# A change to a kernel

A Trainium2 kernel in Tile. Each change is traced through the code before it is run; then its result is given, and at the end why.

## The inputs

From the reference program:

~~~python
D_MODEL = 2048
BATCH = 1
SEQ = 256
DEPTH = 2
GRID_W = 64
HEAD_DIM = 128
NA_HEADS = D_MODEL // HEAD_DIM
NA_WIN_ROWS = 8
NA_WIN_COLS = 16
DIL_GROUPS = ((128, 1), (512, 4), (2048, 16))
DIL_HEADS = 8
ROPE_THETA = 500000.0
ROPE_DIM = HEAD_DIM // 4
D_FF = 4 * D_MODEL
N_MIXERS = 2
BLOCK_Q = 128
EPS = 1e-6
NEG = -1e30
kernel_name = "hybrid_natten_dilated_encoder"
_drawn_inputs = setup_inputs
def setup_inputs(seed: int = 0) -> dict:
    key = jax.random.key(seed)
    ks = jax.random.split(key, 16)
    f32 = jnp.float32
    G = len(DIL_GROUPS)
    def w(k, shape, fan_in):
        return jax.random.normal(k, shape, f32) * (fan_in ** -0.5)
    def gain(k):
        return 1.0 + 0.02 * jax.random.normal(k, (D_MODEL,), f32)
    return {
        "x": jax.random.normal(ks[0], (BATCH, SEQ, D_MODEL), f32),
        "na_norm": gain(ks[1]),
        "na_wqkv": w(ks[2], (D_MODEL, 3 * NA_HEADS * HEAD_DIM), D_MODEL),
        "na_rpb": 0.1 * jax.random.normal(ks[3], (NA_HEADS, 2 * NA_WIN_ROWS - 1, 2 * NA_WIN_COLS - 1), f32),
        "na_wo": w(ks[4], (NA_HEADS * HEAD_DIM, D_MODEL), NA_HEADS * HEAD_DIM),
        "ffn0_norm": gain(ks[5]),
        "ffn0_w1": w(ks[6], (D_MODEL, D_FF), D_MODEL),
        "ffn0_w2": w(ks[7], (D_FF, D_MODEL), D_FF),
        "dil_norm": gain(ks[8]),
        "dil_wqkv": w(ks[9], (D_MODEL, G * 3 * DIL_HEADS * HEAD_DIM), D_MODEL),
        "dil_wo": w(ks[10], (DIL_HEADS * HEAD_DIM, D_MODEL), DIL_HEADS * HEAD_DIM),
        "ffn1_norm": gain(ks[11]),
        "ffn1_w1": w(ks[12], (D_MODEL, D_FF), D_MODEL),
        "ffn1_w2": w(ks[13], (D_FF, D_MODEL), D_FF),
        "final_norm": gain(ks[14]),
    }
def setup_inputs(seed=0):
    import zlib
    import numpy as np
    out = dict(_drawn_inputs(seed))
    spreads = {}
    factors = {'na_norm': 7.214,
     'na_rpb': 2.717,
     'ffn0_norm': 2.935,
     'dil_norm': 8.0,
     'ffn1_norm': 12.824,
     'final_norm': 7.816}
    for name, (base, spread) in spreads.items():
        noise = np.random.default_rng([zlib.crc32(name.encode()), seed]).standard_normal(out[name].shape)
        drawn = base * np.exp(spread * noise) if base else spread * noise
        out[name] = __import__('jax').numpy.asarray(drawn.astype(out[name].dtype))
    for name, factor in factors.items():
        out[name] = (out[name] * factor).astype(out[name].dtype)
    return out
~~~

## The kernel

This version passes the check below. Parts that the changes do not touch are left out, as marked.

~~~python
from contextlib import ExitStack
import concourse.bass as bass
import concourse.tile as tile
from concourse import mybir
from concourse.masks import make_identity
from concourse._compat import with_exitstack
F32 = mybir.dt.float32
F32R = mybir.dt.float32r
AF = mybir.ActivationFunctionType
ALU = mybir.AluOpType
AX = mybir.AxisListType
P = 128
T = 256
# ... lines 14 to 29 left out
        self.after = [[] for _ in range(4)]
# ... lines 31 to 35 left out
def tile_encoder(ctx: ExitStack, tc: tile.TileContext, ins, out):
# ... lines 37 to 39 left out
    opool = ctx.enter_context(tc.tile_pool(name="opool", bufs=4))
    wpool = ctx.enter_context(tc.tile_pool(name="wpool", bufs=3))
    hlpool = ctx.enter_context(tc.tile_pool(name="hlpool", bufs=4))
    small = ctx.enter_context(tc.tile_pool(name="small", bufs=4))
# ... lines 44 to 66 left out
    part = Part()
    part.begin("first")
    def scratch(shape, name):
        if part.name == "first":
            return part.pool.tile(shape, F32, name=name, tag="sums", bufs=1)
        if part.name[0] == "f":
            return part.pool.tile(shape, F32, name=name, tag="h", bufs=2)
        return part.pool.tile(shape, F32, name=name, tag="p", bufs=5 + (part.name == "attention"))
    class Banks:
        pair, single = 2, 1
        spare, order = [], None
        def acc(self):
            self.pair, self.order = (self.pair + 1) % 3, None
            return banks[:, 2 * self.pair:2 * self.pair + 2, :]
# ... lines 81 to 109 left out
    def prep(i, n):
# ... lines 111 to 115 left out
        elif n in (1, 3):
# ... lines 117 to 120 left out
            part = s.w[:, 2 * u:2 * u + 2, :]
            split(hi, lo, part)
    def prep_x(s, n):
        w = s.w
        if n == 0:
            t = s.sums = part.pool.tile([P, 3, 512], F32, name="sums", tag="sums", bufs=1)
# ... lines 127 to 129 left out
        elif n == 1:
# ... lines 131 to 134 left out
            s.hs = part.pool.tile([P, 3, 512], F32R, name="hs", tag="hs", bufs=2)
            nc.scalar.copy(s.hs, s.sums)
        elif n == 2:
            ls = part.pool.tile([P, 3, 512], F32R, name="ls", tag="ls", bufs=2)
            subtract(nc.vector, ls, s.sums, s.hs.bitcast(F32))
# ... lines 140 to 153 left out
    def gemm_cols(w, col, xT, nk, done):
        acc = {}
        made = []
# ... lines 157 to 180 left out
        for j in range(2):
            def ev(j=j):
                b = part.pool.tile([P, 2, T], F32, name="b", tag="b", bufs=2)
                nc.scalar.copy(b, acc[j][:, :, T:])
                z = part.pool.tile([P, 2, T], F32, name="z", tag="z", bufs=2)
# ... lines 186 to 193 left out
    def gemm_rows(w, col, xT, ks, acc, first_k, last_k):
        made = []
        for k in ks:
            def quarter(s, a, k=k):
                if k == first_k and a == 0:
                    pair = ps.acc()
                    for tb in range(2):
                        acc[tb] = pair[:, tb, :]
# ... lines 202 to 208 left out
    def sum_banks():
        first = ps.order is None
        if first:
            l = ps.pair
            a, b = (l + 1) % 3, (l + 2) % 3
            ps.order = [2 * a, 2 * a + 1, 2 * b, 2 * b + 1, 6, 7, 2 * l, 2 * l + 1]
        order, ps.order = ps.order, ps.order[4:] + ps.order[:4]
        ps.spare = order[6:] + order[4:6] if first else order[4:]
        if now["i"] == 0:
            ps.spare = 2 * ps.spare
        ps.taken = {q: order[n] for n, q in enumerate(("2", "4", "S", "3", "1", "6", "7", "5"))}
        return ps.taken
    QUARTERS = (0, 0), (1, 0), (1, 1), (0, 1)
    STD = {(0, 0): "2", (0, 1): "3", (1, 0): "4", (1, 1): "S"}
    def gemm_pair(w, cols, A, sums_of, order, finish, split_end=False, soon=False, negated=False):
        made, q = [], {}
        first_x = [n for n, o in enumerate(order) if o[0] == "x"]
        touched = set()
        def left(pair, which):
            t, u = A[pair // 2], 2 * (pair % 2)
            if pair in sums_of and which in sums_of[pair]:
                return sums_of[pair][which]
            a, ts_ = {"A11": (0, 0), "A12": (1, 0), "S1": (0, 1), "A21": (0, 1), "A22": (1, 1)}[which]
            return [t[:, u + a, h, ts_ * P:(ts_ + 1) * P] for h in range(2)]
        def product(bank, a, b, last):
            if not q:
                q.update({k: banks[:, n, :] for k, n in sum_banks().items()})
            three(q[bank], a, b, bank not in touched, last)
# ... lines 237 to 239 left out
        for n, (kind, pair) in enumerate(order):
            k, u = pair // 2, pair % 2
            loads = [(w[k, cols[c]].rearrange("p (a n) -> p a n", n=512)[:, 2 * u:2 * u + 2, :],
                      2 - 2 * c, 4 - 2 * c) for c in (0, 1)]
            if kind == "x":
                def quarter(s, m, pair=pair, n=n):
                    for bank, a, b in X[2 * m:2 * m + 2]:
                        product(bank, left(pair, a), (s.hi[b], s.lo[b]), n == first_x[-1] and bank in "1567")
            else:
                def quarter(s, m, pair=pair, n=n):
                    tb, c = QUARTERS[m]
                    for kk in range(2):
                        b = 2 * (1 - c) + kk
                        a = (("A11", "A12"), ("A21", "A22"))[tb][kk]
                        product(STD[tb, c], left(pair, a), (s.hi[b], s.lo[b]), n == len(order) - 1 and kk == 1)
            s = Step(kind, loads, quarter)
            s.even = pair % 2 == 0
            steps.append(s)
            made.append(s)
        if split_end:
            ends = made[-2:]
            for e, s in enumerate(ends):
                def quarter(s, m, e=e):
                    tb, c = (e, m // 2) if split_end == "rows" else (m // 2, e)
                    m %= 2
                    pair = order[len(order) - 2 + m][1]
                    for kk in range(2):
                        b = 2 * (1 - c) + kk
                        a = (("A11", "A12"), ("A21", "A22"))[tb][kk]
                        product(STD[tb, c], left(pair, a), (ends[m].hi[b], ends[m].lo[b]), m == 1 and kk == 1)
                s.quarters = quarter
        if made[0] is steps[0]:
            for n in range(2):
                def arriving(s, m, pair=order[n][1]):
# ... lines 274 to 277 left out
                    xs = [(q[STD[tb, c]], left(pair, (("A11", "A12"), ("A21", "A22"))[tb][kk])) for tb in range(2)]
# ... lines 279 to 285 left out
        def begin(m):
            if m == 0:
                C = q["C"] = part.pool.tile([P, 4, 512], F32, name="C", tag="C")
# ... lines 289 to 302 left out
    def last_sum(q, tb, c, out):
        C, own = q["C"][:, 2 * tb + c, :], q[STD[tb, c]]
        if (tb, c) == (1, 0):
            subtract(nc.vector, out, own, C)
        else:
            add(nc.vector, out, C, own)
    class Norm:
        def __init__(self, n, perm, pairs=(), kept=()):
            self.n, self.perm, self.kept, self.own = n, perm, kept, None
            self.many = len(kept) > 1
            self.pairs, self.sums = pairs, {}
# ... lines 314 to 320 left out
        def transposes(self, c, half, which=(0, 1)):
            if 0 in which:
                self.tp = ps.misc()
            for a in which:
                kt = 4 * c + 2 * half + a
                for tb in range(2):
                    nc.tensor.transpose(self.tp[:, a, tb * P:(tb + 1) * P], x[:, tb, kt * P:(kt + 1) * P], ident)
        def parts(self, c, half, halves=(0, 1)):
# ... lines 329 to 331 left out
            if 2 * c + half in self.pairs:
                pair = 2 * c + half
                raw = blocks()
                for a in range(2):
                    k = 4 * c + 2 * half + a
                    src, dst = self.tp[:, a, :], raw[:, 3 + 2 * a:5 + 2 * a, :].rearrange("p u t -> p (u t)")
# ... lines 338 to 341 left out
                if self.many or pair in self.kept:
                    own_parts(raw, xT, half)
                    if pair in self.kept:
                        i = pair if self.n == 0 else now["i"] + (1 if self.many and pair != self.kept[-1] else 3)
                        steps[i].after[0].append(lambda: differences(raw))
                        steps[i].after[2].append(lambda: self.keep(pair, raw))
                    return
                t = part.pool.tile([P, 2, 3, P], F32R, name="xs", tag="xs", bufs=3)
                self.sums[pair] = sums_and_parts(raw, xT, half, t)
                return
            for which, a in [(which, 2 * half + a) for which in ("hi", "lo") for a in halves]:
# ... lines 353 to 370 left out
        def keep(self, pair, raw):
            if self.own is None:
                self.own = part.pool.tile([P, 2, 4, P], F32R, name="xk", tag="xk")
            if self.many:
                three = part.pool.tile([P, 2, 3, P], F32R, name="xs", tag="xs", bufs=len(self.kept))
                own = self.own[:, :, pair % 4, :]
            else:
                three, own = self.own[:, :, :3, :], self.own[:, :, 3, :]
            sum_parts(raw, three, own)
            self.sums[pair] = named(three, own)
# ... lines 381 to 412 left out
    def blocks():
        return part.pool.tile([P, 7, P], F32, name="h", tag="h", bufs=4 if part.name == "first" else 2)
    def ends(t, half):
        return [t[:, 2 * half:2 * half + 2, h, :].rearrange("p a (u t) -> p a u t", u=2) for h in range(2)]
    def whole(b):
        return b[:, 3:7, :].rearrange("p (a u) t -> p a u t", u=2)
    def own_parts(b, t, half):
        hi, lo = ends(t, half)
        nc.scalar.copy(hi, whole(b))
        subtract(nc.vector, lo, whole(b), hi.bitcast(F32))
    def differences(b):
        subtract(nc.vector, b[:, 0:5:4, :], b[:, 3:5, :], b[:, 4:7:2, :])
        subtract(nc.vector, b[:, 1, :], b[:, 3, :], b[:, 4, :])
        subtract(nc.vector, b[:, 2, :], b[:, 5, :], b[:, 1, :])
    def sum_parts(b, sums, kept):
        both = (sums, b[:, 0:3, :]), (kept, b[:, 4, :])
        for to, src in both:
            nc.scalar.copy(to[:, 0], src)
        for to, src in both:
            subtract(nc.vector, to[:, 1], src, to[:, 0].bitcast(F32))
    def named(sums, kept=None):
        names = {name: [sums[:, h, n, :] for h in range(2)] for n, name in enumerate(("S3", "S2", "S4"))}
        if kept is not None:
            names["S1"] = [kept[:, h, :] for h in range(2)]
        return names
    def sums_and_parts(b, t, half, sums):
        differences(b)
        hi, lo = ends(t, half)
        nc.scalar.copy(hi, whole(b))
        nc.scalar.copy(sums[:, 0], b[:, 0:3, :])
        subtract(nc.vector, lo, whole(b), hi.bitcast(F32))
        subtract(nc.vector, sums[:, 1], b[:, 0:3, :], sums[:, 0].bitcast(F32))
        return named(sums)
# ... lines 446 to 475 left out
    def at(i, pe=None, post=None, quarter=1):
# ... lines 477 to 480 left out
    def pending_norm(get, bc):
        def chunk_done(step, c, delay=0, late=0):
            i = steps.index(step)
            for half in range(2):
                at(i + 1 + delay, lambda half=half: get().transposes(c, half), lambda half=half: get().parts(c, half),
                   quarter=1 + half + late)
# ... lines 487 to 501 left out
    class NaHeads:
        def __init__(self, c):
            self.c = c
        def load_bias(self, h):
            if h == 0:
                self.bias = part.pool.tile([P, 4, 6, GRID_W], F32, name="bias", tag="bias", bufs=2)
# ... lines 508 to 515 left out
        def qk(self, which):
            t = [part.pool.tile([P, 4, T], F32R, name="qk", tag="mid", bufs=9) for _ in range(2)]
# ... lines 518 to 533 left out
        def s1_post(self, h):
            p = part.pool.tile([P, 2, T], F32, name="p", tag="p", bufs=6)
# ... lines 536 to 550 left out
        def s2_post(self, h):
            t = [part.pool.tile([P, 2, T], F32R, name="pT", tag="p", bufs=6) for _ in range(2)]
# ... lines 553 to 559 left out
                three(o[:, 0, :], [vo[self.c][:, h, i, kt * P:(kt + 1) * P] for i in range(2)],
                      [t[:, kt, :] for t in pT], kt == 0, kt == 1)
        def s3_post(self, h):
            t = vo[self.c]
            split(t[:, h, 0, :], t[:, h, 1, :], self.o[:, 0, :])
    def softmax_top(p):
        m = small.tile([P, 2], F32, name="m", tag="m")
        nc.vector.tensor_reduce(out=m, in_=p, op=ALU.max, axis=AX.X, negate=True)
        return m
    def softmax_rest(p, m):
        z = small.tile([P, 2], F32, name="sum", tag="sum")
        for tb in range(2):
            nc.scalar.activation(p[:, tb, :], p[:, tb, :], AF.Exp, bias=m[:, tb:tb + 1],
                                 accum_out=z[:, tb:tb + 1])
        nc.vector.reciprocal(z, z)
        for tb in range(2):
            nc.vector.tensor_scalar(out=p[:, tb, :], in0=p[:, tb, :], scalar1=z[:, tb:tb + 1], scalar2=None,
                                    op0=ALU.mult)
    wqkv = ins["na_wqkv"]
    NA_TASKS = ("s1", 0), ("s1", 1), ("s1", 2), ("s2", 0), ("s1", 3), ("s2", 1), ("s3", 0), ("s2", 2), \
        ("s3", 1), ("s2", 3), ("s3", 2), ("s3", 3)
    def head_values(made, q, cp):
        def high(tb, n, src):
            if vo[2 * cp + n] is None:
                vo[2 * cp + n] = opool.tile([P, 4, 2, T], F32R, name="vo", tag="o")
            nc.scalar.activation(vo[2 * cp + n][:, :, 0, tb * P:(tb + 1) * P], src.rearrange("p (h d) -> p h d", d=P),
                                 AF.Copy, scale=n0.r[:, tb:tb + 1])
        def low(tb, n, src):
            hi, lo = [vo[2 * cp + n][:, :, i, tb * P:(tb + 1) * P] for i in range(2)]
            nc.vector.scalar_tensor_tensor(out=lo, in0=src.rearrange("p (h d) -> p h d", d=P),
                                           scalar=n0.r[:, tb:tb + 1], in1=hi.bitcast(F32),
                                           op0=ALU.mult, op1=ALU.subtract)
        i = steps.index(made[-1]) + cp
        for m, (tb, n) in enumerate(QUARTERS):
            if cp:
                made[-1].after[m].append(lambda tb=tb, n=n: last_sum(q, tb, n, q["C"][:, 2 * tb + n, :]))
            def source(tb=tb, n=n):
                return q["C"][:, 2 * tb + n, :] if cp else q[STD[tb, n]]
            at_after(i, m, lambda tb=tb, n=n, source=source: high(tb, n, source()))
            at_after(i + (m + 1) // 4, (m + 1) % 4, lambda tb=tb, n=n, source=source: low(tb, n, source()))
    for cp, pairs, order in ((0, (), range(8)), (1, V_PAIRS, (0, 1, 4, 5, 2, 6, 7, 3))):
        gemm_pair(wqkv, (8 + 2 * cp, 9 + 2 * cp), n0.xT, n0.sums, [("x" if k in pairs else "s", k) for k in order],
                  lambda made, q, cp=cp: head_values(made, q, cp))
    parts = {len(steps) + 1: "attention"}
    for c in range(4):
        H = NaHeads(c)
        H.done = {}
        i = len(steps)
        for n, which in enumerate("qk"):
            made = gemm_cols(wqkv, n * D + c * 512, n0.xT, 4, lambda zs, H=H, which=which: H.done[which](zs))
            made[-1].evac.insert(0, lambda H=H, which=which: H.done.__setitem__(which, H.qk(which)))
        for h in range(4):
            at(i + 1 + h, None, lambda H=H, h=h: H.load_bias(h))
        at(i + 6, None, H.mask_bias)
        for n, (task, h) in enumerate(NA_TASKS):
            u = n * 16 // 12
            j, n = i + 9 + u // 2, 1 + 2 * (u % 2)
            at(j, lambda H=H, h=h, task=task: getattr(H, task + "_pe")(h), lambda: None, quarter=n)
            at_after(j, n, lambda H=H, h=h, task=task: getattr(H, task + "_post")(h))
            if task == "s1":
                if n == 1:
                    at(j, lambda: None, lambda H=H, h=h: H.s1_rest(h), quarter=1)
                else:
                    at(j, None, lambda H=H, h=h: H.s1_rest(h))
    def out_rows(w, xT, nk, norm, chunk_done, order, late_block=None):
        accs = [{} for _ in range(NB)]
        for c, k in order:
            made = gemm_rows(w, c * 512, xT, [k], accs[c], 0, nk - 1)
            if k == nk - 1:
                add_rows(made, c, accs[c], norm, chunk_done, late_block)
    def begin_norm(n, perm, pairs=(), kept=()):
        norms[n] = Norm(n, perm, pairs + kept, kept)
        return pending_norm(lambda: norms[n], n == 2)
    FF_PAIRS, FF_KEPT = (2, 4, 6), (5,)
    def ff_order(pairs, order=range(8)):
        return [("x" if k in pairs else "s", k) for k in order]
    parts[len(steps) + 9] = "feed-forward"
    out_rows(ins["na_wo"], vo, 4, lambda: norms[1], begin_norm(1, False, FF_PAIRS, FF_KEPT),
             [(c, k) for c in range(3) for k in range(3)] + [(c, 3) for c in range(3)] + [(3, k) for k in range(4)], 2)
    def ffn(norm, w1, w2, next_norm, next_done):
# ... lines 640 to 648 stand in the diff
                    nc.scalar.activation(c, c, AF.Relu, scale=norm.r[:, tb:tb + 1])
                    nc.scalar.activation(c, c, AF.Square)
                for m, (tb, n) in enumerate(QUARTERS):
                    made[-1].after[m].append(lambda tb=tb, n=n: last_sum(q, tb, n, q["C"][:, 2 * tb + n, :]))
                    if m < 2:
                        at_after(i, m, lambda tb=tb, n=n: squared_relu(tb, n))
                    else:
                        at_after(i, 1, lambda tb=tb, n=n: steps[i + 2].ahead.append(lambda: squared_relu(tb, n)))
                        at_after(i, m, lambda m=m: steps[i + 2].kind != "x" and steps[i + 2].ahead[m - 2]())
                for r in range(4):
                    held = {}
                    def pe(r=r, held=held):
                        held["t"] = t = ps.misc()
                        for a in range(2):
                            f = 2 * r + a
                            for tb in range(2):
                                nc.tensor.transpose(t[:, a, tb * P:(tb + 1) * P],
                                                    q["C"][:, 2 * tb + f // 4, f % 4 * P:(f % 4 + 1) * P], ident)
                    def post(r=r, held=held):
                        c, half, pair = 2 * cp + r // 2, r % 2, 4 * cp + r
                        if half == 0:
                            hT[c] = opool.tile([P, 4, 2, T], F32R, name="hT", tag="o")
                        if pair in pairs2:
                            raw = blocks()
# ... lines 673 to 678 stand in the diff
                            raw = blocks()
                            nc.scalar.copy(raw[:, 3:7, :].rearrange("p (a u) t -> p a (u t)", u=2), held["t"])
                            own_parts(raw, hT[c], half)
                            def late_sums():
                                t = part.pool.tile([P, 2, 3, P], F32R, name="hs", tag="h", bufs=2)
                                sum_parts(raw, t, hT[c][:, 2 * half, :, P:])
                                sums[pair] = named(t)
                            steps[i + 6].after[0].append(lambda: differences(raw))
                            steps[i + 6].after[2].append(late_sums)
                        else:
                            to = hT[c][:, 2 * half:2 * half + 2]
                            split(to[:, :, 0, :], to[:, :, 1, :], held["t"])
                    at(i + 1, pe, post, quarter=r)
            for cp in range(2):
                more = g and not cp
                order = ff_order(FF_PAIRS + FF_KEPT, (0, 1, 2, 5, 3, 4, 6, 7)) if more else ff_order(FF_PAIRS)
                gemm_pair(w1, (4 * g + 2 * cp, 4 * g + 2 * cp + 1), norm.xT, norm.sums, order, lambda made, q, cp=cp: hidden(made, q, cp))
            w2g = w2[4 * g:4 * (g + 1)]
            def to(cp, tb, c):
                return x[:, tb, cp * 1024 + c * 512:cp * 1024 + (c + 1) * 512]
            def residual(made, q, cp, parted, last=last, final=final):
                def put(tb, c):
                    add(nc.vector, to(cp, tb, c), to(cp, tb, c), q[STD[tb, c]])
                def early(n):
                    C = q["C"]
                    if n == 0:
                        o = x[:, 0, cp * 1024:(cp + 1) * 1024]
                        add(nc.vector, o, o, C[:, 0:2, :].rearrange("p a n -> p (a n)"))
                    else:
                        subtract(nc.vector, to(cp, 1, 0), to(cp, 1, 0), C[:, 2, :])
                        add(nc.vector, to(cp, 1, 1), to(cp, 1, 1), C[:, 3, :])
                def bring(first=0):
                    nc.gpsimd.dma_start(x[:, first:, cp * 1024:(cp + 1) * 1024],
                                        q["C"][:, 2 * first:, :].rearrange("p (t a) n -> p t (a n)", a=2),
                                        accum_op=ALU.add)
                if not parted:
                    i = steps.index(made[-1])
                    if last and not final:
                        for n in range(2):
                            made[-1].after[n].append(lambda n=n: early(n))
                    else:
                        at_after(i + 1, 1, bring)
                    for m, (tb, c) in enumerate(QUARTERS):
                        made[-1].after[m].append(lambda tb=tb, c=c: put(tb, c))
                    if final:
                        for c in range(2):
                            at(i + 4 + c, None, lambda c=c: next_norm().squares(c))
                    elif last:
                        for c in (2 * cp, 2 * cp + 1):
                            made[-1].post.append(lambda c=c: next_norm().squares(c))
                            next_done(made[-1], c, c % 2)
                    return
                if final:
                    f = fin[0]
                    made[5].evac.append(lambda: bring(1))
                    made[-2].after[0].append(lambda: early(0))
                    made[-2].after[1] += [lambda: put(0, 0), lambda: f.square(2, 0), lambda: f.times_gain(2, 0),
                                          lambda: f.three_parts(0)]
                    made[-2].after[3] += [lambda: put(0, 1), lambda: f.square(3, 0), lambda: f.times_gain(0, 1),
                                          lambda: f.root(0)]
                    made[-1].after[1] += [lambda: put(1, 0), lambda: f.by_scalar(1, 0), lambda: f.square(2, 1),
                                          lambda: f.with_gain(0, 0), lambda: f.with_gain(3, 0),
                                          lambda: f.three_parts(1), lambda: f.by_scalar(2, 0)]
                    made[-1].after[3] += [lambda: put(1, 1), lambda: f.square(3, 1), lambda: f.times_gain(2, 1),
                                          lambda: f.root(1), lambda: f.by_vector(0, 1), lambda: f.by_scalar(1, 1),
                                          lambda: f.with_gain(3, 1), lambda: f.by_scalar(2, 1)]
                    return
                for tb in range(2):
                    made[-2].after[1 + 2 * tb].append(lambda tb=tb: put(tb, 0))
                for n in range(2):
                    made[-2].after[1 + n].append(lambda n=n: early(n))
                made[-2].post.append(lambda: next_norm().squares(NB - 2))
                for tb in range(2):
                    made[-1].after[1 + 2 * tb].append(lambda tb=tb: put(tb, 1))
                made[-1].post.append(lambda: next_norm().squares(NB - 1))
                made[-2].post.append(lambda: ps.spare.extend([ps.taken["2"], ps.taken["4"]]))
                next_done(made[-2], NB - 2, late=1)
                next_done(made[-1], NB - 1, late=1)
            for cp in range(2):
                parted = last and cp == 1
                order = range(8) if cp or last and not final else (0, 1, 2, 4, 3, 6, 5, 7)
                pairs = pairs2 + (second,) * (cp and not last)
                if final and cp:
                    order = (0, 1, 2, 3, 5, 4, 6, 7)
                elif parted:
                    order, pairs = (0, 1, 2, 4, 3, 5, 6, 7), (3, 5)
                gemm_pair(w2g, (2 * cp, 2 * cp + 1), hT, sums, ff_order(pairs, order), lambda made, q, cp=cp, parted=parted: residual(made, q, cp, parted),
                          ("rows" if final else "columns") if parted else False, parted and not final, not last or final)
    ffn(norms[1], ins["ffn0_w1"], ins["ffn0_w2"], lambda: norms[2], begin_norm(2, True, (4,), (5, 6, 7)))
    n2 = norms[2]
    wd = ins["dil_wqkv"]
    first_v = {}
    dil_oT = [None] * 2
    rope = {}
    def load_rope():
        for name in ("rope_c", "rope_s"):
            rope[name] = part.pool.tile([32, T], F32, name=name)
            nc.scalar.dma_start(rope[name], ins[name])
    def make_rope():
        dm = part.pool.tile([P, 2, 512], F32, name="dmask", tag="mid", bufs=9)
        nc.scalar.dma_start(dm, ins["dmask"].rearrange("p (t k) -> p t k", t=2))
        rope["mask"] = dm
        for which, scale in (("q", SCALE), ("k", 1.0)):
            a = part.pool.tile([P, T], F32, name="ra", tag="ra" + which)
            b = part.pool.tile([32, T], F32, name="rb", tag="rb" + which)
            nc.vector.tensor_scalar(out=a, in0=n2.bc, scalar1=scale, scalar2=None, op0=ALU.mult)
            nc.vector.tensor_tensor(out=b, in0=a[:32], in1=rope["rope_s"], op=ALU.mult)
            nc.vector.tensor_tensor(out=a[:32], in0=a[:32], in1=rope["rope_c"], op=ALU.mult)
            rope[which] = (a, b)
    SWAP = [(i + 16) % 32 for i in range(32)]
    class DilHeads:
        def __init__(self, hh):
            self.hh = hh
            self.q, self.k, self.v, self.sc = {}, {}, first_v[hh], {}
        def qk(self, which, g):
            dt = F32R if g == 0 else F32
            t = [part.pool.tile([P, 4, T], dt, name="qk", tag="mid", bufs=9) for _ in range(2 if g == 0 else 1)]
            getattr(self, which)[g] = t
            a, b = rope[which]
            def turn(j, z):
                o = z if g == 0 else t[0][:, 2 * j:2 * j + 2, :]
                sh = part.pool.tile([32, 2, T], F32, name="sh", tag="p", bufs=5)
                nc.vector.stream_shuffle(sh, z[:32], SWAP)
                nc.vector.tensor_tensor(out=sh, in0=sh, in1=b.unsqueeze(1).to_broadcast([32, 2, T]), op=ALU.mult)
                nc.vector.tensor_tensor(out=o, in0=z, in1=a.unsqueeze(1).to_broadcast([P, 2, T]), op=ALU.mult)
                nc.vector.tensor_tensor(out=o[:32], in0=o[:32], in1=sh, op=ALU.add)
            def parts(j, z):
                if g == 0:
                    split(t[0][:, 2 * j:2 * j + 2, :], t[1][:, 2 * j:2 * j + 2, :], z)
            def done(zs):
                late.append(lambda: turn(0, zs[0]))
                late.append(lambda: [turn(1, zs[1]), parts(0, zs[0])])
                late.append(lambda: parts(1, zs[1]))
            return done
        def v_out(self, g, acc):
            t = part.pool.tile([P, 2, 512], F32, name="v", tag="mid", bufs=9)
            self.v[g] = t
            for tb in range(2):
                nc.scalar.activation(t[:, tb, :], acc[tb], AF.Copy, scale=n2.r[:, tb:tb + 1])
        def s1_pe(self, h, g):
            s = ps.misc()
            self.s = s
            n = T if g == 0 else P
            for tb in range(2):
                blk = slice(tb * P, (tb + 1) * P)
                keys = slice(0, T) if g == 0 else blk
                q, k = [t[:, h, blk] for t in self.q[g]], [t[:, h, keys] for t in self.k[g]]
                if g == 0:
                    three(s[:, tb, :], q, k, True, True)
                else:
                    nc.tensor.matmul(s[:, tb, :n], q[0], k[0], start=True, stop=True)
        def s1_scores(self, h, g):
            if h % 2 == 0 and g == 0:
                pool, tag = ((opool, "o"), (part.pool, "sc"))[h // 2]
                self.sc[h // 2] = pool.tile([P, 2, 2, 512], F32, name="sc", tag=tag)
            p = self.sc[h // 2][:, h % 2]
            ks = (slice(0, 256), slice(256, 384), slice(384, 512))[g]
            n = T if g == 0 else P
            nc.vector.tensor_tensor(out=p[:, :, ks], in0=self.s[:, :, :n], in1=rope["mask"][:, :, ks], op=ALU.add)
            if g == 2:
                self.top = softmax_top(p)
        def s1_post(self, h, g):
            if g == 2:
                softmax_rest(self.sc[h // 2][:, h % 2], self.top)
            else:
                self.s1_scores(h, g)
        def s2_pe(self, h):
            p = self.sc[h // 2][:, h % 2]
            self.pt = [ps.misc() for _ in range(2)]
# ... lines 848 to 853 left out
        def s2_post(self, h):
            pT = part.pool.tile([P, 4, T], F32R, name="dpT", tag="mid", bufs=9)
            hi, lo = pT[:, 0:2, :], pT[:, 2:4, :]
            t = part.pool.tile([P, 2, T], F32, name="dpTd", tag="p", bufs=5)
# ... lines 858 to 909 left out
    gemm_pair(wd, (4, 5), n2.xT, n2.sums, ff_order((5, 6), (0, 1, 2, 3, 5, 4, 6, 7)), two_groups)
    gemm_pair(wd, (10, 16), n2.xT, n2.sums, ff_order((5, 6, 7), (0, 1, 2, 5, 3, 6, 7, 4)), one_half)
    s0 = len(steps)
    parts[s0 + 1] = "second attention"
# ... lines 914 to 945 left out
    class Final:
        perm = False
        def __init__(self):
            self.ss = small.tile([P, 2, NB], F32, name="ss", tag="ss", bufs=2)
            self.part = small.tile([P, 2], F32, name="part", tag="part", bufs=1)
# ... lines 951 to 969 left out
        def three_parts(self, tb):
            o = self.part[:, tb:tb + 1]
            nc.vector.tensor_reduce(out=o, in_=self.ss[:, tb, :NB - 1], op=ALU.add, axis=AX.X)
            nc.vector.tensor_scalar(out=o, in0=o, scalar1=1.0 / D, scalar2=EPS, op0=ALU.mult, op1=ALU.add)
        def root(self, tb):
            ms = small.tile([P, 1], F32, name="fms", tag="fms", bufs=2)
            nc.vector.tensor_scalar(out=ms, in0=self.ss[:, tb, NB - 1:], scalar1=1.0 / D,
                                    scalar2=self.part[:, tb:tb + 1], op0=ALU.mult, op1=ALU.add)
# ... lines 978 to 1074 left out
    for i, s in enumerate(steps):
        now["i"] = i
        if i in parts:
            part.begin(parts[i])
# ... lines 1079 to 1100 left out
        if i:
            p = steps[i - 1]
            p.w = p.hi = p.lo = p.hs = p.sums = None
    part.end()
# ... lines 1105 to 1157 left out
~~~

## The check

Each version is built for the chip and then run in the instruction-level simulator with its race detector on. The run must end, and the outputs must be finite and agree with the reference within bounds. A version can fail by a data race, a semaphore race, a deadlock, NaN or inf, wrong values, a read of memory that it has not written, or a refusal by the build. The simulator fills memory that was never written with NaN and refuses most reads of bytes that still belong to an earlier tile. Tile gives a tile its slot at its first write; tiles of one tag take their slots in the order in which the code first writes them, while other ready work may be reordered; a deadlock over slots is found when the kernel is built. The race detector takes semaphore waits and drains, with what follows from them, as order. Queue order serves between TensorE's matmuls and transposes, except in the row-tile case below; on another engine it does not order a compute instruction's write after an earlier compute instruction's read, whatever the distance. It also counts as data races, when nothing orders them, two engines on one PSUM bank and 32-partition quadrant, reads included; two matmuls from different row tiles of one tiling mode into one bank and quadrant; and two Pool instructions in which different Q7 cores both read or both write the same 16 partitions, the cores being counted from each operand's start partition. A wait on an engine's compute instruction covers its earlier compute instructions. Most reads of SBUF or PSUM bytes last written under another tensor's name are refused, padding included.

## Change 1, to the kernel above

~~~diff
--- before.py
+++ after.py
@@ -640,9 +640,10 @@
         for g in range(4):
             last = g == 3
             final = last and next_done is None
-            pairs2, second = ((3, 5) if last and not final else (2, 3, 5)), None if last else 6
+            pairs2, second = (2, 3, 5), None if last else 6
+            once = 2 if last and not final else None
             hT, sums = [None] * 4, {}
-            def hidden(made, q, cp, hT=hT, sums=sums, pairs2=pairs2, second=second):
+            def hidden(made, q, cp, hT=hT, sums=sums, pairs2=pairs2, second=second, once=once):
                 i = steps.index(made[-1]) + 1
                 def squared_relu(tb, n):
                     c = q["C"][:, 2 * tb + n, :]
@@ -673,6 +674,13 @@
                             nc.scalar.copy(raw[:, 3:7, :].rearrange("p (a u) t -> p a (u t)", u=2), held["t"])
                             def parts_of(c=c, half=half, raw=raw, pair=pair):
                                 t = part.pool.tile([P, 2, 3, P], F32R, name="hs", tag="hsum", bufs=3)
+                                if pair == once:
+                                    own_parts(raw, hT[c], half)
+                                    differences(raw)
+                                    own = part.pool.tile([P, 2, P], F32R, name="h1", tag="h", bufs=2)
+                                    sum_parts(raw, t, own)
+                                    sums[pair] = named(t, own)
+                                    return
                                 sums[pair] = sums_and_parts(raw, hT[c], half, t)
                             steps[i + (3 if cp else 2 * r - 1)].after[1].append(parts_of)
                         elif pair == second:
~~~

### Trace

1. Hunk by hunk. Hunk 1: in `ffn`, `g == 3` with a next norm (ffn0 only) gets `pairs2` (2, 3, 5) in place of (3, 5); `once` is 2 there and None elsewhere; `hidden` takes it as a default. Hunk 2: for `pair == once`, `parts_of` splits the blocks, takes differences and allocates `own` [P, 2, P] F32R on tag "h" (bufs=2). It fills `t` (tag "hsum", bufs=3) and `own`, then names S1..S4. No semaphore or new PSUM tile.

2. Which calls take the new branch? `pair = 4 * cp + r`, so only cp=0, r=2, g=3 of ffn0. In ffn1 `final` is true at g=3, hence `once` is None and `pairs2` was already (2, 3, 5).

3. How is pair 2 read? For w2 cp=0, `order` is range(8), kinds s s x x s x s s. For cp=1, parted, `pairs = (3, 5)`, so pair 2 is "s" and needs the plain A21. An ordinary `sums_and_parts` runs `differences` first, which puts b4-b6 into block 4, and then stores it at hT's A21/S1 place. The new branch runs `own_parts` before `differences`, so hT keeps A11=b3, A21=b4, A12=b5, A22=b6.

4. Does cp=0 find S1? `named(t, own)` adds key "S1" as `kept[:, h, :]`, and `left` looks in `sums_of[2]` before hT. A11, A12, A21, A22 are not keys and fall to hT. S3, S2, S4 are blocks 0, 1, 2 of the differences, in the order that `named` gives. Values agree in both passes.

5. Shapes: `to[:, 0]` of `own` is [P, P], source `b[:, 4, :]` [P, P]; the low half is written by `subtract` with `.bitcast(F32)`, as `keep` does. Both halves are written before the matmuls. Operands are SBUF on ScalarE and VectorE.

6. First x step now is n=2, formerly n=3. `first_x[-1]` remains 5, so the last flags on banks 1, 5, 6, 7 stay; `bank not in touched` starts each bank at its first product. `sum_banks` runs at the first product in either case. The hidden transposes of cp=1 sit at step 1 of this gemm; later bank writes follow their reads by tracked dependencies.

7. Tag "hsum": g=2 uses three tiles, last read in its w2 cp=1, before the g=3 tiles are needed. Now g=3 allocates t2, t3, t5: three slots, same as groups 0 to 2. Nothing waits on itself.

8. Tag "h" with two slots is the serious question. With i the first step of w1 cp=1: raw2 is written at i+1 quarter 2, raw3 at i+1 quarter 3. `parts_of` for r=2 runs at `2 * r - 1` = i+3; for r=3 at i+5. At i+3 both slots are taken when `own` asks for its first write. raw2 cannot give way, since that very write reads `b[:, 4, :]` and the subtraction reads it again. So `own` needs raw3's slot, whose readers stand later in code.

9. Is that a cycle? raw3's readers are `differences`, two ACT copies and two subtractions. They write raw3, hT[1] and t3. hT[1] was allocated by the r=2 post and written by the pair 2 branch before `own`; t3 has an "hsum" slot, and its predecessor t2 is first written by the copy just ahead of `own`. None needs `own`, nor a new "h" tile. Other ready work may be scheduled ahead, so they can run, free raw3, and `own` follows. It costs time but closes no loop.

10. After that `own` holds one slot until the S1 products of w2 cp=0 step 2. raw5, at step 1 of w2 cp=0, takes the other when raw2 ends, which depends only on `own` being filled. No raw6 exists, as `second` is None. The S1 reader at step 2 comes before raw5's parts at step 3 and needs nothing of raw5. Norm 2 squares and blocks come from the end of this gemm, after `own` is released. Where `scratch` is called is left out; no verdict rests on it.

11. Space: `own` is 1024 bytes per partition, under raw's 3584, so the tag's slot size is unchanged.

12. Weighing: numerics add one pair of the seven-product form in a single group, as other groups already have. The riskiest access is the first write of `own` on full tag "h"; the independence of raw3's readers closes it. A deadlock is the residual risk, should the scheduler not advance them. A pass is forecast.

Verdict before the run: it passes the check (chance of passing: 69 in 100).

### Result

The version deadlocked.

~~~text
DeadlockException: Deadlock detected!
Tile h1_8106 (needed by I-8108, InstTensorCopy from kernel.py::430) is waiting for a slot of tag 'h' of pool 'feed-forward' (bufs=2); all of that tag's slots are held by h_8027, h_8039.
Tile w_8131 (needed by I-8132, InstDMACopy from kernel.py::99) is waiting for a slot of tag 'w' (without tag= or offset=, a tile's tag is its name) of pool 'wpool' (bufs=3); all of that tag's slots are held by w_7984, w_8045, w_8085.
If the tiles on a line above must be live at the same time, raise bufs= for their tag or give some of them another tag.
  line 1162, in kernel: with tile.TileContext(nc) as tc:
~~~

## Trying a fix

h1_8106 is `own`: its first write, the copy of `b[:, 4, :]` in `sum_parts`, finds both slots of tag 'h' held by h_8027 (raw2) and h_8039 (raw3). raw2 is that copy's source, so raw3 must end, but its `parts_of` stands at i+5, two steps later in code. Step 8 saw this; step 9 relied on those readers being advanced. Likely the waiting ScalarE copy holds back later ScalarE work, weight splits included, so w_7984, w_8045 and w_8085 stay and w_8131 waits too. The `own` allocation at i+3 set it off. A repair has to put raw3's last reader ahead of `own` in code. Running pair 2's parts at i+6 does so without more space; the first product needing them is at i+10.

~~~diff
--- before.py
+++ after.py
@@ -683,5 +683,5 @@
                                     return
                                 sums[pair] = sums_and_parts(raw, hT[c], half, t)
-                            steps[i + (3 if cp else 2 * r - 1)].after[1].append(parts_of)
+                            steps[i + (3 if cp else 6 if pair == once else 2 * r - 1)].after[1].append(parts_of)
                         elif pair == second:
                             raw = blocks()
~~~

At i+6 raw3's copies and subtractions all precede `own`, which takes its slot; raw2 then ends and raw5, first written at i+9, takes the other. "hsum" still carries three tiles, now in the order 3, 2, 5, and no space is added. raw2 lives three steps longer, so a left-out user of tag "h" between i+3 and i+6 is the main risk. The tail before pair 2's products at i+10 leaves room. Chance of passing: 85 in 100.

The patched version passed the check.

The pass confirms that placing pair 2's parts behind raw3's last reader removes the deadlock, with bufs=2 and all of the change kept; the patched version was not run on a chip. It cures the fault and gives up the early start of pair 2's split, now at i+6. The run does not test the guessed link from the waiting ScalarE copy to the weight loads. The reordering is not the only possible repair, as the try put it: the message also names a third slot on tag 'h', which would take more space, or another tag for `own`; neither was run.

## Why change 1 failed

A tile gets its slot at its first write, and a slot is freed only by the last access of the tile in it. A third tile on a two-slot tag therefore has to wait until one of the two ends, and an end that stands after it in code is not sure to come when its readers include work written behind the waiting copy on the same engine, one that keeps its written order, as raw3's ScalarE copies are. Before the change each `parts_of` read its own blocks and took no new tile of tag "h", so none of them could wait for an 'h' slot that its own or a later `parts_of` had to free.

On a chip. The build stops while the instructions are being ordered, so no program exists and nothing reaches a chip.

The trace in hindsight. Step 9 went wrong. Step 8 had counted correctly, and step 9 then closed the case with "Other ready work may be scheduled ahead, so they can run, free raw3, and `own` follows."

It looked only at the data and the slots that raw3's readers need. It never looked at what stands between `steps[i + 3]` and `steps[i + 5]`: two steps' weight loads from a pool with `bufs=3`, their splits, and other work on ScalarE, where the blocked copy sits. The offset `2 * r - 1` and `bufs=2` were printed and showed three tiles live at once in code order.

Step 10 starts from `own` being filled, so it rests on step 9. Step 12 named the right access and closed it with the same assumption.

To carry over. When a helper adds a tile to a full tag, count the live tiles in code order at its first write; if every slot is held by a tile that is still to be read by that write itself, or by work that needs it or stands behind it on an engine that keeps its written order, as with a source that pins one slot and a tile that is read again steps later, expect a deadlock rather than counting on the scheduler to bring those readers forward.
